# A change to a kernel

A Trainium2 kernel in Tile. Each change is traced through the code before it is run; then its result is given, and at the end why.

## The inputs

From the reference program:

~~~python
D_MODEL = 1024
BATCH = 1
SEQ = 512
DEPTH = 1
CHUNK = 64
N_MEM = 256
EPS = 1e-6
NEG_INF = -1e30
N_NORMS = 6
BRANCH_DIM = D_MODEL // 2
N_BRANCH = 3
HEAD_DIM = 64
A_Q_HEADS = BRANCH_DIM // HEAD_DIM
A_KV_HEADS = 2
A_GROUP = A_Q_HEADS // A_KV_HEADS
A_Q_DIM = A_Q_HEADS * HEAD_DIM
A_KV_DIM = A_KV_HEADS * HEAD_DIM
WINDOW = 128
WINDOW_CHUNKS = WINDOW // CHUNK
ATT_BLOCK = 128
SGU_CHUNK = 128
SGU_GROUPS = 4
SGU_DIM = BRANCH_DIM
SGU_GROUP_DIM = SGU_DIM // SGU_GROUPS
POOL_WINDOWS = (2, 4, 8, 16)
POOL_GROUPS = 4
POOL_DIM = BRANCH_DIM
POOL_GROUP_DIM = POOL_DIM // POOL_GROUPS
IN_SIZES = (A_Q_DIM, A_KV_DIM, A_KV_DIM, SGU_DIM, SGU_DIM, POOL_DIM, N_BRANCH * D_MODEL)
IN_DIM = A_Q_DIM + 2 * A_KV_DIM + 2 * SGU_DIM + POOL_DIM + N_BRANCH * D_MODEL
MEM_HEADS = 4
MEM_HEAD_DIM = 128
MEM_DIM = MEM_HEADS * MEM_HEAD_DIM
D_FF = 4 * D_MODEL
kernel_name = "hybrid_gated_parallel_streaming_trunk"
_drawn_inputs = setup_inputs
def setup_inputs(seed: int = 0) -> dict:
    key = jax.random.key(seed)
    ks = jax.random.split(key, 20)
    f32 = jnp.float32
    def dense(k, shape, fan_in):
        return jax.random.normal(k, shape, f32) * (fan_in ** -0.5)
    return {
        "x": jax.random.normal(ks[0], (BATCH, SEQ, D_MODEL), f32),
        "mem": jax.random.normal(ks[1], (BATCH, N_MEM, D_MODEL), f32),
        "g_norm": 1.0 + 0.1 * jax.random.normal(ks[2], (DEPTH, N_NORMS, D_MODEL), f32),
        "g_mem": 1.0 + 0.1 * jax.random.normal(ks[3], (DEPTH, D_MODEL), f32),
        "w_in": dense(ks[4], (DEPTH, D_MODEL, IN_DIM), D_MODEL),
        "attn_sinks": 0.5 * jax.random.normal(ks[5], (DEPTH, A_Q_HEADS), f32),
        "w_spatial": dense(ks[6], (DEPTH, SGU_GROUPS, SGU_CHUNK, SGU_CHUNK), SGU_CHUNK),
        "b_spatial": 1.0 + 0.1 * jax.random.normal(ks[7], (DEPTH, SGU_GROUPS, SGU_CHUNK), f32),
        "g_sgu": 1.0 + 0.1 * jax.random.normal(ks[8], (DEPTH, SGU_DIM), f32),
        "w_pool": dense(ks[9], (DEPTH, POOL_GROUPS, POOL_GROUP_DIM, POOL_GROUP_DIM), POOL_GROUP_DIM),
        "pool_scale": 1.0 + 0.1 * jax.random.normal(ks[10], (DEPTH, POOL_DIM), f32),
        "w_branch": dense(ks[11], (DEPTH, N_BRANCH, BRANCH_DIM, D_MODEL), BRANCH_DIM),
        "w_out": dense(ks[12], (DEPTH, D_MODEL, D_MODEL), D_MODEL),
        "w_q_mem": dense(ks[13], (DEPTH, D_MODEL, MEM_DIM), D_MODEL),
        "w_kv_mem": dense(ks[14], (DEPTH, D_MODEL, 2 * MEM_DIM), D_MODEL),
        "w_o_mem": dense(ks[15], (DEPTH, MEM_DIM, D_MODEL), MEM_DIM),
        "w_up": dense(ks[16], (DEPTH, D_MODEL, D_FF), D_MODEL),
        "w_down": dense(ks[17], (DEPTH, D_FF, D_MODEL), D_FF),
    }
def setup_inputs(seed=0):
    import zlib
    import numpy as np
    out = dict(_drawn_inputs(seed))
    spreads = {}
    factors = {'attn_sinks': 23.983}
    for name, (base, spread) in spreads.items():
        noise = np.random.default_rng([zlib.crc32(name.encode()), seed]).standard_normal(out[name].shape)
        drawn = base * np.exp(spread * noise) if base else spread * noise
        out[name] = __import__('jax').numpy.asarray(drawn.astype(out[name].dtype))
    for name, factor in factors.items():
        out[name] = (out[name] * factor).astype(out[name].dtype)
    return out
~~~

## The kernel

This version passes the check below. Parts that the changes do not touch are left out, as marked.

~~~python
import math
from contextlib import ExitStack
import numpy as np
import concourse.bass as bass
import concourse.tile as tile
from concourse import mybir
from concourse._compat import with_exitstack
F32 = mybir.dt.float32
F32R = mybir.dt.float32r
AF = mybir.ActivationFunctionType
ALU = mybir.AluOpType
AX = mybir.AxisListType
P = 128
D = 1024
S = 512
NT = S // P
KD = D // P
HALF = 256
M = 256
EPS = 1e-6
NEG = -8e30
NSLOT, NHALF, NBIG = 29, 9, 8
# ... lines 23 to 27 left out
UPK, UP0 = 4, 6
NPAIR = 4
# ... lines 30 to 35 left out
T_GATE = T_PC + 4
T_BR = T_GATE + 24
T_OUT = T_BR + 12
T_QM = T_OUT + 8
T_KM = T_QM + 4
T_VM = T_KM + 4
T_OM = T_VM + 4
T_UP = T_OM + 4
T_DN = T_UP + 32
START = (T_K, T_V, T_Q)
N_W = T_DN + 32
C_ID, C_MA, C_M0, C_RC = 0, 128, 384, 640
C_N = 656
# ... lines 49 to 55 stand in the diff
    sl = ctx.enter_context(tc.tile_pool(name="sl", bufs=1))
    pp = ctx.enter_context(tc.tile_pool(name="pp", bufs=8, space=bass.MemoryType.PSUM))
    cs = per.tile([P, C_N], F32, name="cs")
    vc = per.tile([P, V_N], F32, name="vc")
    ident = cs[:, C_ID:C_ID + P]
    ones = per.tile([P, 1], F32, name="ones")
    mhalf = per.tile([P, 4], F32, name="mhalf")
    nc.vector.memset(ones, 1.0)
    nc.vector.memset(mhalf, -0.5)
    def slot(name, dt=F32, shape=None):
        return sl.tile(shape or [P, S], dt, name=name, tag="slot", bufs=NSLOT)
    late = []
    def half(name):
        return late[0].tile([P, HALF], F32, name=name, tag="half", bufs=NHALF)
    def tiny(name):
        return sl.tile([P, 4], F32, name=name, tag=name, bufs=3)
    def pair(name, shape=None):
        return slot(name + "h", F32R, shape), slot(name + "l", F32R, shape)
    def pair_of(pool, name):
        return tuple(pool.tile([P, S], F32R, name=name + z, tag="act", bufs=2 * KD) for z in "hl")
    def bank(name="ps"):
        return pp.tile([P, 512], F32, name=name, tag="ps")
    keep = tc.keep_in_program_order
    def mm(*args, **kw):
        keep(nc.tensor.matmul(*args, **kw))
    def turn(o, i):
        keep(nc.tensor.transpose(o, i, ident))
    wdma = {}
    nparts = [0]
    def parts_of(name, shape=None):
        nparts[0] += 1
        pool, n = (late[0], NMORE) if late and nparts[0] % 4 == 0 else (wp, NRING)
        return tuple(pool.tile(shape or [P, 1024], F32R, name=f"w{c}{name}", tag=f"w{c}", bufs=n) for c in ("hi", "lo"))
    def wraw(i):
        return wp.tile([P, 1024], F32, name=f"wraw{i}", tag="wraw", bufs=2)
    def wtiles(i):
        return wraw(i), *parts_of(i)
    def wtile(i, fence=()):
        raw, hi, lo = wtiles(i)
        wdma[i] = nc.sync.dma_start(raw, wst[i]).ins
        with ExitStack() as c:
            for ins in fence:
                c.enter_context(tc.issue_after(ins))
            split(hi, lo, raw)
        return hi, lo
    def after(i, dst, src):
        with tc.issue_after(wdma[i]):
            nc.sync.dma_start(dst, src)
    def free(ins):
        return ins
    def split(hi, lo, src, order=free):
        return (order(nc.scalar.copy(hi, src)).ins,
                order(nc.vector.tensor_tensor(lo, src, hi.bitcast(F32), op=ALU.subtract)).ins)
    def split_scaled(hi, lo, src, g, order=free):
        order(nc.scalar.activation(hi, src, AF.Identity, scale=g))
        order(nc.vector.scalar_tensor_tensor(lo, src, g, hi.bitcast(F32), op0=ALU.mult, op1=ALU.subtract))
    def mm3(o, a, b, first, last):
        mm(o, lhsT=a[0], rhs=b[0], start=first, stop=False)
        mm(o, lhsT=a[0], rhs=b[1], start=False, stop=False)
        mm(o, lhsT=a[1], rhs=b[0], start=False, stop=last)
    def blk(w, j, n=P):
        return tuple(z[:, j * n:(j + 1) * n] for z in w)
    def cut(act, lo, hi):
        return tuple(z[:, lo:hi] for z in act)
    def halfcut(hf):
        return hf * HALF, (hf + 1) * HALF
    def gemm(w, act, j0, nk, ps, lo=0, hi=S):
        for k in range(nk):
            mm3(ps, blk(w, j0 + k), cut(act[k], lo, hi), k == 0, k == nk - 1)
    def sqacc(sacc, src, first, n, eng=None, order=free):
        if first:
            order(nc.scalar.activation(sacc, src, AF.Square))
        else:
            sq = half("sq") if n == HALF else slot("sq")
            order(nc.scalar.activation(sq, src, AF.Square))
            order((eng or nc.vector).tensor_tensor(sacc, sacc, sq, op=ALU.add))
    class Rstd:
        def __init__(self, sacc, n, dim=D):
            self.t = n // P
            ps = bank()
            for i in range(self.t):
                mm(ps[:, i:i + 1], lhsT=sacc[:, i * P:(i + 1) * P], rhs=ones, start=True, stop=True)
            ms, self.rs = tiny("ms"), sl.tile([P, 4], F32, name="rs", tag="rs", bufs=4)
            nc.vector.tensor_scalar(ms[:, :self.t], ps[:, :self.t], 1.0 / dim, EPS, op0=ALU.mult, op1=ALU.add)
            nc.gpsimd.tensor_tensor(self.rs[:, :self.t], ms[:, :self.t], mhalf[:, :self.t], op=ALU.pow)
        def spread(self):
            ps = bank()
            for i in range(self.t):
                mm(ps[:, i * P:(i + 1) * P], lhsT=self.rs[:, i:i + 1].broadcast_to([P, P]), rhs=ident,
                   start=True, stop=True)
            return ps[:, :self.t * P]
        def copied(self):
            n = self.t * P
            t = half("rb") if n == HALF else slot("rb")
            self.end = nc.vector.tensor_copy(t, self.spread()).ins
            return t
    with ExitStack() as c1:
        a = c1.enter_context(tc.tile_pool(name="a", bufs=1))
        def whole(name, dt=F32, shape=None):
            return a.tile(shape or [P, 4, HALF], dt, name=name, tag="s", bufs=8)
        rows2 = [a.tile([P, 2, S], F32, name=f"xr{i}", tag="wq", bufs=4) for i in range(4)]
        prob = {0: whole("s0")}
        warm, ps = slot("warm"), bank()
        nc.vector.memset(warm, 0.0)
        nc.scalar.activation(warm[:, P:2 * P], warm[:, :P], AF.Identity)
        for _ in range(WARM):
            mm(ps[:, :P], lhsT=warm[:, :P], rhs=warm[:, :P], start=True, stop=True)
        x0 = [slot(f"x0_{k}") for k in range(KD)]
        xg = [pair(f"xg{k}") for k in range(KD)]
# ... lines 165 to 190 left out
        def block(i, w=None, fence=()):
            ps = bank()
            gemm(w or wtile(i, fence), xg, 0, KD, ps)
            return ps
# ... lines 195 to 227 left out
        def products(n):
            ks = max(n - 1, 0) * P
# ... lines 230 to 238 left out
        def scores(i):
# ... lines 240 to 244 left out
            mx, ng, es, den, rd = (tiny(z) for z in ("mx", "ng", "es", "den", "rd"))
# ... lines 246 to 257 left out
        def normalised(i):
            es, den, rd = stats[i]
# ... lines 260 to 264 left out
        def turned(i):
            n, h = units[i]
            ptr[i] = tuple(whole(f"t{i}{z}", F32R, [P, 2, S]) for z in "hl")
            for kb in range(2 if n else 1):
                pt = bank()
# ... lines 270 to 272 left out
        def mixed(i):
            n, h = units[i]
            r = slice(h * 64, (h + 1) * 64)
            ks = max(n - 1, 0)
            po = bank()
# ... lines 278 to 319 left out
        for i in range(len(units) + LAG):
# ... lines 321 to 332 left out
            if i == 0:
                pt = bank()
# ... lines 335 to 358 left out
        nc.gpsimd.tensor_tensor(rsv, msv, mhalf, op=ALU.pow)
        def sub(o, p, q):
            nc.vector.tensor_tensor(o, p, q, op=ALU.subtract)
        def add(o, p, q):
            nc.vector.tensor_tensor(o, p, q, op=ALU.add)
        def mul(o, p, q):
            nc.vector.tensor_tensor(o, p, q, op=ALU.mult)
# ... lines 366 to 370 left out
        xs = {i: tuple(whole(f"x{i}{z}", F32R) for z in "hl") for i in (5, 7, 6, 3)}
        def quarters(j):
            lo, hi = rows2[j], rows2[2 + j]
# ... lines 374 to 398 left out
        wq, sg, acc, pss = {}, {}, {}, {}
        def quarter(n, ab, of="wq"):
# ... lines 401 to 411 left out
        def gready(n, i):
            if i == 1:
                src = wq[0]
            if i == 5:
                for pp in range(2):
                    add(wq[0][pp], wq[0][pp], wq[1][pp])
                src = wq[0]
            if i == 2:
                src = wq[2] = quarter(n, 2, "raw")
            if i == 6:
                src = wq[0]
            if i == 7:
                src = wq[1]
            if i == 4:
                for pp in range(2):
                    add(wq[0][pp], wq[0][pp], wq[2][pp])
                src = wq[0]
            if i == 3:
                src = quarter(n, 3, "raw")
            ws = []
# ... lines 432 to 473 left out
        def bunit(n, cc, t, ws):
# ... lines 475 to 477 left out
            if n == 0:
                acc[t, cc] = slot(f"acc{t}{cc}")
                nc.scalar.copy(acc[t, cc], ps)
            else:
                z = sg[t, cc]
                mul(z, z, ps)
                add(acc[t, cc], acc[t, cc], z)
        def bready(n, cc):
            return [wtile(T_BR + 4 * n + 2 * cc + p) for p in range(2)]
        def spatial():
            yb = quad("ybh"), quad("ybl")
            ys[1] = each(yb)
            for g in range(4):
                ps = bank()
                for n in range(NT):
                    mm(ps[:, n * P:(n + 1) * P], lhsT=vn[n][:, g * P:(g + 1) * P], rhs=wsT[:, g, :], start=True, stop=True)
                t = slot(f"sp{g}")
                nc.vector.tensor_tensor(t.rearrange("p (n i) -> p n i", n=NT), ps.rearrange("p (n i) -> p n i", n=NT),
                                        bsp[:, g:g + 1, :].broadcast_to([P, NT, P]), op=ALU.add)
                mul(t, t, u[:, g, :])
                split(*ys[1][g], t)
        def pooled():
            ps = [bank() for _ in range(4)]
            for g in range(4):
                mm(ps[g], lhsT=wpool[:, g, :], rhs=c[:, g, :], start=True, stop=True)
            yc = quad("ych"), quad("ycl")
            ys[2] = each(yc)
            for g in range(4):
                split_scaled(*ys[2][g], ps[g], vc[:, V_PS + g:V_PS + g + 1])
        mg = []
        def merged(hf):
            if not mg:
                mg.extend(pair(f"mg{k}") for k in range(KD))
            for k in range(0, KD, 2):
                pt = bank()
                for kk2 in range(2):
                    for tb in range(2):
                        turn(pt[:, kk2 * HALF + tb * P:kk2 * HALF + (tb + 1) * P],
                             acc[2 * hf + tb, k // 4][:, (k % 4 + kk2) * P:(k % 4 + kk2 + 1) * P])
                for kk2 in range(2):
                    split(*cut(mg[k + kk2], *halfcut(hf)), pt[:, kk2 * HALF:(kk2 + 1) * HALF])
        G = [1, 5, 2, 6, 7, 4, 3]
        steps = [("B", 0, 0), ("B", 0, 1), ("S",), ("P",)] + [("G", 0, i) for i in G] + [("G", 1, i) for i in G] + [
            ("B", 1, 0), ("B", 1, 1)] + [("G", 2, i) for i in G] + [("E", 0), ("E", 1)]
        got = {}
        def prepare(st):
            if st == ("B", 0, 1):
                quarters(0)
                for t in range(NT):
                    nc.vector.scalar_tensor_tensor(vn[t], vn[t], rsv[:, t:t + 1], gsg, op0=ALU.mult, op1=ALU.mult)
            if st == ("S",):
                quarters(1)
                gathered(0)
            if st[0] == "B":
                return bready(*st[1:])
            if st[0] == "G":
                return gready(*st[1:])
            if st[0] == "E":
                return bready(2, st[1])
        for n in range(-2, len(steps)):
            if n + 2 < len(steps):
                got[n + 2] = prepare(steps[n + 2])
            if n < 0:
                continue
            st = steps[n]
            if st[0] == "B":
                for t in range(NT):
                    bunit(*st[1:], t, got[n])
            if st[0] == "S":
                spatial()
            if st[0] == "P":
                pooled()
            if st[0] == "G":
                gproduct(*st[1:], got[n])
        e = got[len(steps) - 2], got[len(steps) - 1]
        for t in range(NT):
            for cc in range(2):
                bunit(2, cc, t, e[cc])
# ... lines 556 to 612 stand in the diff
        mt = {}
        def fetched(k):
            mt[k] = half(f"mt{k}")
            nc.gpsimd.dma_start(mt[k], memT[k * P:(k + 1) * P, :])
        def memory(k):
            if k + 4 < KD:
                fetched(k + 4)
            split_scaled(*mx[k], mt[k], vc[:, V_GM + k:V_GM + k + 1])
# ... lines 621 to 761 stand in the diff
        rel = {}
        def relu2(ps, i, lo, hi):
            g, a, j = i // 8, i % 8 // 4, i % 4
            if (g, a) not in rel:
                rel[g, a] = f.tile([P, NPAIR, S], F32, name=f"r{g}{a}", tag="r", bufs=2)
            z = rel[g, a][:, j, lo:hi]
            nc.scalar.activation(z, ps[:, :hi - lo], AF.Relu)
            nc.scalar.activation(z, z, AF.Square)
        def whole(name):
            return f.tile([P, 1024], F32, name=name, tag="q", bufs=8)
        qs = {}
        def loads(g, *quarters):
            for ab in quarters:
                for pp in range(2):
                    i = T_DN + 8 * g + 4 * ab[0] + 2 * ab[1] + pp
                    qs[g, ab, pp] = whole(f"q{ab[0]}{ab[1]}")
# ... lines 778 to 796 stand in the diff
            relu2(ps, j, 0, HALF)
        loads(0, (0, 0), (0, 1))
# ... lines 799 to 822 stand in the diff
            relu2(ps, i, 0, S)
        acc, sums = {}, {}
        def sub(o, p, q):
            nc.vector.tensor_tensor(o, p, q, op=ALU.subtract)
        def add(o, p, q):
            nc.vector.tensor_tensor(o, p, q, op=ALU.add)
        def halves(g, a):
            return rel[g, a][:, :, :HALF], rel[g, a][:, :, HALF:]
        def parts(src, name):
            act = parts_of(f"a{name}", [P, NPAIR, HALF])
            split(*act, src)
            return act
        def ready(g, i):
            def q(ab, pp):
                return qs[g, ab, pp]
            def new(name):
                sums[g, name] = f.tile([P, NPAIR, HALF], F32, name=name, tag="s", bufs=2)
                return sums[g, name]
            def plus(ab, of):
                for pp in range(2):
                    nc.gpsimd.dma_start(q(ab, pp), wst[T_DN + 8 * g + 4 * of[0] + 2 * of[1] + pp],
                                        accum_op=ALU.add)
            a0, a1 = halves(g, 0)
            if i == 1:
                first, second = a0, (0, 0)
            if i == 7:
                first, second = new("s3"), (0, 1)
                sub(first, a0, a1)
            if i > 1 and i != 7:
                b0, b1 = halves(g, 1)
            if i == 5:
                first, second = new("s1"), (0, 0)
                sub(first, b1, a1)
            if i == 6:
                first, second = new("s2"), (0, 0)
                add(first, sums[g, "s1"], a0)
            if i == 4:
                first, second = b1, (0, 0)
            if i == 3:
                first, second = sums[g, "s2"], (1, 1)
                sub(first, first, b0)
            if i == 2:
                first, second = b0, (1, 0)
            act, ws = parts(first, i), []
# ... lines 867 to 872 left out
            return act, ws
        def product(g, i, act, ws):
            for tb in range(2):
                ps = bank()
                for j in range(NPAIR):
                    mm3(ps, tuple(z[:, j, tb * P:(tb + 1) * P] for z in act), cut(ws[j // 2], j % 2 * 512, j % 2 * 512 + 512),
                        j == 0, j == NPAIR - 1)
                if g == 0:
                    acc[i, tb] = (slot(f"m{i}{tb}") if i not in (1, 7) else
                                  f.tile([P, S], F32, name=f"m{i}{tb}", tag="m", bufs=4))
                    nc.scalar.copy(acc[i, tb], ps)
                else:
                    add(acc[i, tb], acc[i, tb], ps)
        RESULT = {(0, 0): 2, (0, 1): 3, (1, 0): 4, (1, 1): 7}
        def combine():
            for tb in range(2):
                p = {n: acc[n, tb] for n in range(1, 8)}
                add(p[2], p[2], p[1])
# ... lines 891 to 896 left out
        xt, gy = {}, []
        def down(a, act, ws):
            for t in range(NT):
                hf, tb = divmod(t, 2)
                got, ms = [], None
                for lo, hi in ((0, 512), (512, 768), (768, 1024)) if a and t == NT - 1 else ((0, 512), (512, 1024)):
                    n, c = hi - lo, lo // 512
                    ps = bank()[:, :n]
                    for j in range(4):
                        x2 = cut(act[j], t * P, (t + 1) * P) if a else tuple(z[:, j, tb * P:(tb + 1) * P] for z in act[hf])
                        mm3(ps, x2, cut(ws[j], lo, hi), j == 0, j == 3)
                    yv = acc[RESULT[hf, c], tb][:, lo - 512 * c:hi - 512 * c]
# ... lines 909 to 915 stand in the diff
                            nc.vector.tensor_scalar_add(m2, s2, EPS)
                        else:
                            add(m2, s2, ms)
                        got.append((lo, hi, yv, yg))
                        ms = m2
# ... lines 921 to 932 stand in the diff
                steps += [("U", u - 4), ("U", u - 3), ("M", g, 1), ("U", u - 2), ("U", u - 1), ("M", g, 7)]
            steps += [("U", u), ("M", g, 5), ("U", u + 1), ("M", g, 6), ("U", u + 2), ("M", g, 4), ("U", u + 3),
                      ("M", g, 3), ("M", g, 2)]
        steps += [("C",)] + [("U", i) for i in range(28, 32)] + [("D", 0), ("D", 1)]
        def prepare(st):
            if st[0] == "U":
                return wtile(T_UP + st[1])
            if st[0] == "D":
                a = st[1]
                if a == 0:
                    gy.extend(slot(f"gy{c}") for c in range(2))
                    for c in range(2):
                        nc.sync.dma_start(gy[c], rows[0:1, 1032 + c * 512:1032 + (c + 1) * 512].broadcast_to([P, 512]))
                if a == 0:
                    act = [tuple(f.tile([P, NPAIR, HALF], F32R, name=f"e{c}", tag="q", bufs=8) for c in "hl")
                           for _ in range(2)]
                    for z, src in zip(act, halves(3, a)):
                        split(*z, src)
                else:
                    act = [pair(f"e{j}") for j in range(4)]
                    for j in range(4):
                        split(*act[j], rel[3, a][:, j, :])
                ws = [wtile(T_DN + 24 + 4 * a + j) for j in range(4)]
                if a == 0:
                    for t in range(NT):
                        xt[t] = whole(f"xt{t}")
                        nc.sync.dma_start(xt[t], xd[t * P:(t + 1) * P, :])
                return act, ws
            if st[0] == "M":
                g, i = st[1:]
                if st[1:] == (0, 1):
                    loads(0, (1, 1), (1, 0))
                got = ready(g, i)
                if i == 4 and g < 2:
                    loads(g + 1, (0, 0), (0, 1))
                if i == 2 and g < 2:
                    loads(g + 1, (1, 1), (1, 0))
                return got
        got = {}
        for n in range(-2, len(steps)):
            if n >= 0 and steps[n] == ("D", 0):
                got[n + 1] = prepare(steps[n + 1])
            if n + 2 < len(steps) and n + 2 != len(steps) - 1:
                got[n + 2] = prepare(steps[n + 2])
# ... lines 977 to 985 stand in the diff
            elif st[0] == "C":
                combine()
            else:
                down(st[1], *got.pop(n))
def _stationary(w, cols):
    k = w.shape[0] // P
    return [np.ascontiguousarray(w[:, c].reshape(k, P, P).transpose(1, 0, 2)).reshape(P, k * P) for c in cols]
def _stream(w_in, w_branch, w_out, w_q_mem, w_kv_mem, w_o_mem, w_up, w_down):
    r = np.arange
    blocks = lambda o, n: [r(o + i * P, o + (i + 1) * P) for i in range(n)]
# ... lines 996 to 1002 stand in the diff
    t += _stationary(w_in, blocks(768, 4))
    t += _stationary(w_in, blocks(1792, 4))
    for n in range(3):
        w = w_in[:, 2304 + n * D:2304 + (n + 1) * D]
        t += [two(w, 4 * a + 2 * p, c) for a in range(2) for c in range(2) for p in range(2)]
    for n in range(3):
        wb = w_branch[n]
# ... lines 1010 to 1020 stand in the diff
    return np.stack(t)
def _constants():
    c = np.zeros((P, C_N), np.float32)
    c[:, C_ID:C_ID + P] = np.eye(P)
    q = np.arange(P)[:, None] // 64
    k = np.arange(256)[None, :] // 64
    c[:, C_MA:C_MA + 256] = np.where((k <= q + 2) & (k >= q), 0.0, NEG)
    c[:, C_M0:C_M0 + 256] = np.where(k <= q, 0.0, NEG)
    c[:, C_RC:C_RC + 16] = 1.0 / (np.arange(16) + 1.0)
    return c
def kernel(**inputs):
    import concourse.bacc as bacc
    from concourse.bass_utils import run_bass_kernel_spmd
    v = {k: np.asarray(a) for k, a in inputs.items()}
    cols = lambda a: a.reshape(-1, P).T
# ... lines 1036 to 1048 stand in the diff
    nc = bacc.Bacc("TRN2", target_bir_lowering=False, num_devices=1)
    args = [nc.dram_tensor(k, a.shape, mybir.dt.from_np(a.dtype), kind="ExternalInput").ap()
            for k, a in arrays.items()]
    args.append(nc.dram_tensor("out", (S, D), F32, kind="ExternalOutput").ap())
    with tile.TileContext(nc) as tc:
        trunk(tc, *args)
    r = run_bass_kernel_spmd(nc, [arrays], core_ids=[0])
    return r.results[0]["out"][None]
~~~

## The check

Each version is built for the chip and then run in the instruction-level simulator with its race detector on. The run must end, and the outputs must be finite and agree with the reference within bounds. A version can fail by a data race, a semaphore race, a deadlock, NaN or inf, wrong values, a read of memory that it has not written, or a refusal by the build. The simulator fills memory that was never written with NaN and refuses most reads of bytes that still belong to an earlier tile. Tile gives a tile its slot at its first write; tiles of one tag take their slots in the order in which the code first writes them, while other ready work may be reordered; a deadlock over slots is found when the kernel is built. The race detector takes semaphore waits and drains, with what follows from them, as order. Queue order serves between TensorE's matmuls and transposes, except in the row-tile case below; on another engine it does not order a compute instruction's write after an earlier compute instruction's read, whatever the distance. It also counts as data races, when nothing orders them, two engines on one PSUM bank and 32-partition quadrant, reads included; two matmuls from different row tiles of one tiling mode into one bank and quadrant; and two Pool instructions in which different Q7 cores both read or both write the same 16 partitions, the cores being counted from each operand's start partition. A wait on an engine's compute instruction covers its earlier compute instructions. Most reads of SBUF or PSUM bytes last written under another tensor's name are refused, padding included.

## Change 1, to the kernel above

~~~diff
--- before.py
+++ after.py
@@ -49,7 +49,7 @@
 V_G, V_GM, V_PS = 0, 48, 56
 V_N = 60
 @with_exitstack
-def trunk(ctx: ExitStack, tc: tile.TileContext, xT, memT, wst, cst, vec, rows, wsp, wpl, out):
+def trunk(ctx: ExitStack, tc: tile.TileContext, xT, xt0, memT, wst, cst, vec, rows, wsp, wpl, out):
     nc = tc.nc
     per = ctx.enter_context(tc.tile_pool(name="per", bufs=1))
     wp = ctx.enter_context(tc.tile_pool(name="wp", bufs=1))
@@ -556,57 +556,40 @@
                 if (t, cc) == (2, 0):
                     merged(0)
     late.append(ctx.enter_context(tc.tile_pool(name="late", bufs=1)))
-    x = [slot(f"x{k}") for k in range(KD)]
-    for k in range(KD):
-        after(T_BR + 9, x[k], xT[k * P:(k + 1) * P, :])
+    x = [[slot(f"x{t}{c}") for c in range(2)] for t in range(NT)]
+    for t in range(NT):
+        for c in range(2):
+            after(T_BR + 9, x[t][c], xt0[t * P:(t + 1) * P, c * 512:(c + 1) * 512])
     def gvec(i, k):
         return vc[:, V_G + i * KD + k:V_G + i * KD + k + 1]
-    class Boundary:
-        def __init__(self, big, w0, act, nk, gi, xg):
-            self.big, self.w0, self.act, self.nk, self.gi, self.xg = big, w0, act, nk, gi, xg
-            self.ws, self.yg, self.sa, self.sb, self.r, self.rb, self.rx = ({} for _ in range(7))
-        def block(self, hf, d0, d1):
-            nk, per = self.nk, KD // self.nk
-            for d in range(d0, d1):
-                if hf == 0 and d % per == 0:
-                    self.ws[d // per] = wtile(self.w0 + d // per)
-                if d == 0:
-                    self.sa[hf] = half("sa")
-                if d % 4 == 0:
-                    self.yg[hf, d // 4] = self.big(f"yg{hf}{d}")
-            pss = {d: bank() for d in range(d0, d1)}
-            for ks in ((0, nk - 1), (nk - 1, nk)):
-                for d in range(d0, d1):
-                    for k in range(*ks):
-                        mm3(pss[d][:, :HALF], blk(self.ws[d // per], (d % per) * nk + k),
-                            cut(self.act[k], *halfcut(hf)), k == 0, k == nk - 1)
-            for d in range(d0, d1):
-                ps = pss[d][:, :HALF]
-                sqacc(self.sa[hf], ps, d == 0, HALF)
-                nc.scalar.activation(self.yg[hf, d // 4][:, d % 4, :], ps, AF.Identity, scale=gvec(self.gi, d))
-        def gemm(self, hf, d0=0, d1=KD):
-            for d in range(d0, d1, 2):
-                self.block(hf, d, d + 2)
-        def sums(self, hf):
-            self.r[hf] = Rstd(self.sa[hf], HALF)
-        def norm(self, hf, d0=0, d1=KD):
-            lo, hi = halfcut(hf)
-            if d0 == 0:
-                self.rb[hf] = self.r[hf].spread()
-                self.sb[hf] = half("sb")
-            rb = self.rb[hf]
-            for d in range(d0, d1):
-                yg, xs = self.yg[hf, d // 4][:, d % 4, :], x[d][:, lo:hi]
-                nc.vector.tensor_tensor(yg, yg, rb, op=ALU.mult)
-                nc.vector.tensor_tensor(xs, xs, yg, op=ALU.add)
-                split_scaled(*cut(self.xg[d], lo, hi), xs, gvec(self.gi + 1, d))
-                sqacc(self.sb[hf], xs, d == 0, HALF, nc.gpsimd)
-        def xsums(self, hf):
-            self.rx[hf] = Rstd(self.sb[hf], HALF)
+    def rstd(ss):
+        ms, rs = tiny("rm")[:, 0:1], tiny("rr")[:, 0:1]
+        nc.vector.scalar_tensor_tensor(ms, ss[:, 0:1], EPS, ss[:, 1:2], op0=ALU.add, op1=ALU.add)
+        nc.gpsimd.tensor_tensor(rs, ms, mhalf[:, 0:1], op=ALU.pow)
+        return rs
+    def squares(ss, c, src):
+        nc.scalar.activation(slot("sq"), src, AF.Square, scale=1.0 / 32, accum_out=ss[:, c:c + 1])
+    def residual(t, ss, yg):
+        rs = rstd(ss)
+        for c in range(2):
+            nc.vector.scalar_tensor_tensor(x[t][c], yg[c], rs, x[t][c], op0=ALU.mult, op1=ALU.add)
+        ss = tiny("sx")
+        for c in range(2):
+            squares(ss, c, x[t][c])
+        return rstd(ss)
+    def by_channel(hf, dst, gi):
+        for k in range(0, KD, 2):
+            pt = bank()
+            for j in range(2):
+                for tb in range(2):
+                    turn(pt[:, j * HALF + tb * P:j * HALF + (tb + 1) * P],
+                         x[2 * hf + tb][k // 4][:, (k % 4 + j) * P:(k % 4 + j + 1) * P])
+            for j in range(2):
+                split_scaled(*cut(dst[k + j], *halfcut(hf)), pt[:, j * HALF:(j + 1) * HALF], gvec(gi, k + j))
     with ExitStack() as c2:
         m = c2.enter_context(tc.tile_pool(name="m", bufs=1))
-        def big(name, dt=F32):
-            return m.tile([P, 4, HALF], dt, name=name, tag="big", bufs=NBIG)
+        def big(name, dt=F32, shape=None):
+            return m.tile(shape or [P, 4, HALF], dt, name=name, tag="big", bufs=NBIG)
         ssm = half("ssm")
         mh = [(big(f"mh{i}", F32R), big(f"ml{i}", F32R)) for i in range(2)]
         mx = [tuple(z[:, k % 4, :] for z in mh[k // 4]) for k in range(KD)]
@@ -621,141 +604,133 @@
             sqacc(ssm, mt[k], k == 0, M, nc.gpsimd)
         for k in range(4):
             fetched(k)
+        def grow(name, at):
+            g = big(name, F32, [P, 1024])
+            nc.sync.dma_start(g, rows[0:1, at:at + 1024].broadcast_to([P, 1024]))
+            return g
+        g1, ygs, sss, rx = grow("g1", 2056), {}, {}, {}
+        wout = {}
+        yg0 = [big(f"yg{i}", F32, [P, 2, S]) for i in range(2)]
+        def projected(c, t):
+            ps = bank()
+            for k in range(KD):
+                mm3(ps, cut(mg[k], t * P, (t + 1) * P), blk(wout[c, k // 2], k % 2, 512), k == 0, k == KD - 1)
+            if c == 0:
+                sss[t] = tiny("sy")
+            squares(sss[t], c, ps)
+            ygs[t, c] = slot("yg") if c else yg0[t // 2][:, t % 2, :]
+            mul(ygs[t, c], ps, g1[:, c * 512:(c + 1) * 512])
+            if c:
+                rx[t] = residual(t, sss[t], (ygs[t, 0], ygs[t, 1]))
         xm = [pair_of(m, f"xm{k}") for k in range(KD)]
-        first = Boundary(big, T_OUT, mg, KD, 1, xm)
-        for d in range(0, KD, 2):
-            first.gemm(0, d, d + 2)
-            if d == 0:
-                merged(1)
-            memory(d)
-            memory(d + 1)
-        first.gemm(1, 0, 2)
-        first.sums(0)
-        first.gemm(1, 2, 4)
-        first.norm(0, 0, 4)
+        for c in range(2):
+            for p in range(4):
+                wout[c, p] = wtile(T_OUT + 4 * c + p)
+            for t in range(NT):
+                projected(c, t)
+                if (c, t) == (0, 0):
+                    merged(1)
+                memory(4 * c + t)
         rm = Rstd(ssm, M)
-        first.gemm(1, 4, 6)
-        first.norm(0, 4, 8)
-        first.gemm(1, 6, 8)
+        by_channel(0, xm, 2)
+        km = [pair(f"km{h}", [P, 2, M]) for h in range(2)]
         rbm = rm.copied()
-        qm = [pair(f"qm{h}") for h in range(4)]
-        wqm, rbx = [wtile(T_QM + h) for h in range(4)], {}
-        def qsplit(hf, h, ps):
-            t = half("qt")
-            nc.vector.tensor_tensor(t, ps[:, :HALF], rbx[hf], op=ALU.mult)
-            split(*cut(qm[h], *halfcut(hf)), t)
-        pss = [bank() for _ in range(4)]
-        for k in range(KD):
-            for h in range(4):
-                mm3(pss[h][:, :HALF], blk(wqm[h], k), cut(xm[k], 0, HALF), k == 0, k == KD - 1)
-            if k == 1:
-                first.sums(1)
-            if k == 2:
-                first.xsums(0)
-            if k == 4:
-                first.norm(1)
-        rbx[0] = first.rx[0].copied()
-        for h in range(4):
-            qsplit(0, h, pss[h])
-        km = [pair(f"km{h}", [P, 2, M]) for h in range(2)]
         def keys(h):
             ps = bank()
             gemm(wtile(T_KM + h), mx, 0, KD, ps[:, :M], 0, M)
             t = half("kt")
             nc.vector.tensor_tensor(t, ps[:, :M], rbm, op=ALU.mult)
             split(*(z[:, h % 2, :] for z in km[h // 2]), t)
+        for h in range(3):
+            keys(h)
+        by_channel(1, xm, 2)
+        keys(3)
+        sc = 1.0 / math.sqrt(128.0)
+        qm, vm, om = {}, {}, {}
+        wvm, sx, ptm = [], {}, {}
+        rsc = [per.tile([P, NT], F32, name=f"rsc{i}") for i in range(2)]
+        for t in range(NT):
+            for z, f in zip(rsc, (sc, -sc)):
+                nc.vector.tensor_scalar_mul(z[:, t:t + 1], rx[t], f)
+        def act(name, shape=None, dt=F32R):
+            return m.tile(shape or [P, S], dt, name=name, tag="act", bufs=2 * KD)
         def queries(h):
             ps = bank()
-            gemm(wqm[h], xm, 0, KD, ps[:, :HALF], HALF, S)
-            if h == 0:
-                rbx[1] = first.rx[1].copied()
-            qsplit(1, h, ps)
-        vm, wvm = [pair(f"vm{t}") for t in range(2)], []
-        pvm = {}
-        def values(t, k0, k1):
+            gemm(wtile(T_QM + h), xm, 0, KD, ps)
+            qm[h] = pair(f"qm{h}")
+            split(*qm[h], ps)
+        def mscores(t, hp):
+            sx[t, hp] = bank()
+            for j in range(2):
+                h = 2 * hp + j
+                mm3(sx[t, hp][:, j * 256:(j + 1) * 256], cut(qm[h], t * P, (t + 1) * P),
+                    tuple(z[:, j, :] for z in km[hp]), True, True)
+        def softmax(t, hp):
+            ng, den, rd = (tiny(z)[:, 0:2] for z in ("ng", "den", "rd"))
+            ps = sx[t, hp].rearrange("p (j k) -> p j k", j=2)
+            s = sx[t, hp] = act(f"sx{t}{hp}", [P, 2, M], F32) if hp else slot(f"sx{t}{hp}", F32, [P, 2, M])
+            nc.vector.tensor_reduce(ng, ps, op=ALU.max, axis=AX.X)
+            nc.vector.tensor_scalar_mul(ng, ng, rsc[1][:, t:t + 1])
+            for j in range(2):
+                nc.scalar.activation(s[:, j, :], ps[:, j, :], AF.Exp, bias=ng[:, j:j + 1], scale=rsc[0][:, t:t + 1],
+                                     accum_out=den[:, j:j + 1])
+            nc.vector.reciprocal(rd, den)
+            mul(s, s, rd.unsqueeze(2).broadcast_to([P, 2, M]))
+        def values(t):
             if not wvm:
                 wvm.extend(wtile(T_VM + i) for i in range(4))
-            if k0 == 0:
-                pvm[t] = bank()
-            for k in range(k0, k1):
-                mm3(pvm[t], cut(mx[k], t * P, (t + 1) * P), blk(wvm[k // 2], k % 2, 512), k == 0, k == KD - 1)
-            if k1 == KD:
-                split_scaled(*vm[t], pvm[t], rm.rs[:, t:t + 1])
-        sc = 1.0 / math.sqrt(128.0)
-        om = [pair(f"om{h}") for h in range(4)]
-        sx, ptm, omend = {}, {}, {}
-        def mscores(t):
-            sx[t] = [bank() for _ in range(2)]
-            for h in range(4):
-                mm3(sx[t][h // 2][:, h % 2 * 256:(h % 2 + 1) * 256], cut(qm[h], t * P, (t + 1) * P),
-                    tuple(z[:, h % 2, :] for z in km[h // 2]), True, True)
-        def softmax(t):
-            ng, den, rd = tiny("ng"), tiny("den"), tiny("rd")
-            for hp in range(2):
-                ps = sx[t][hp].rearrange("p (j k) -> p j k", j=2)
-                hs = slice(2 * hp, 2 * hp + 2)
-                s = sx[t][hp] = slot(f"sx{t}{hp}", F32, [P, 2, 256])
-                nc.vector.tensor_reduce(ng[:, hs], ps, op=ALU.max, axis=AX.X)
-                nc.vector.tensor_scalar_mul(ng[:, hs], ng[:, hs], -sc)
-                for j in range(2):
+            ps = bank()
+            for k in range(KD):
+                mm3(ps, cut(mx[k], t * P, (t + 1) * P), blk(wvm[k // 2], k % 2, 512), k == 0, k == KD - 1)
+            vm[t] = pair(f"vm{t}")
+            split_scaled(*vm[t], ps, rm.rs[:, t:t + 1])
+        def mturned(hp):
+            for j in range(2):
+                for kb in range(2):
+                    pt = bank()
+                    for t in range(NT):
+                        turn(pt[:, t * P:(t + 1) * P], sx[t, hp][:, j, kb * P:(kb + 1) * P])
                     h = 2 * hp + j
-                    nc.scalar.activation(s[:, j, :], ps[:, j, :], AF.Exp, bias=ng[:, h:h + 1], scale=sc,
-                                         accum_out=den[:, h:h + 1])
-                nc.vector.reciprocal(rd[:, hs], den[:, hs])
-                nc.vector.tensor_tensor(s, s, rd[:, hs].unsqueeze(2).broadcast_to([P, 2, 256]), op=ALU.mult)
-        def mturned(t):
-            hf, tt = divmod(t, 2)
-            if tt == 0:
-                ptm[hf] = [(big(f"pmh{hf}{kb}", F32R), big(f"pml{hf}{kb}", F32R)) for kb in range(2)]
+                    ptm[h, kb] = tuple(z(f"p{h}{kb}{i}") for i, z in enumerate([lambda n: slot(n, F32R)] * 2 if hp else [act] * 2))
+                    split(*ptm[h, kb], pt)
+        def mmixed(h):
+            po = bank()
             for kb in range(2):
-                pt = bank()
-                for h in range(4):
-                    turn(pt[:, h * P:(h + 1) * P], sx[t][h // 2][:, h % 2, kb * P:(kb + 1) * P])
-                split(*(z[:, :, tt * P:(tt + 1) * P] for z in ptm[hf][kb]), pt.rearrange("p (h i) -> p h i", h=4))
-        def mmixed(hf):
-            for h in range(4):
-                po = bank()
-                for kb in range(2):
-                    mm3(po[:, :HALF], cut(vm[kb], h * P, (h + 1) * P), tuple(z[:, h, :] for z in ptm[hf][kb]),
-                        kb == 0, kb == 1)
-                omend[hf] = split(*cut(om[h], *halfcut(hf)), po[:, :HALF])
+                mm3(po, cut(vm[kb], h * P, (h + 1) * P), ptm[h, kb], kb == 0, kb == 1)
+            om[h] = act(f"om{h}h"), act(f"om{h}l")
+            split(*om[h], po)
+        for hp in range(2):
+            for h in (2 * hp, 2 * hp + 1):
+                queries(h)
+            for t in range(NT):
+                mscores(t, hp)
+            for t in range(NT):
+                softmax(t, hp)
+        values(0)
+        mturned(0)
+        values(1)
+        for h in range(2):
+            mmixed(h)
+        mturned(1)
+        for h in range(2, 4):
+            mmixed(h)
+        g3, rx3 = grow("g3", 3080), {}
         xf = [pair(f"xf{k}") for k in range(KD)]
-        second = Boundary(big, T_OM, om, 4, 3, xf)
-        for h in range(4):
-            keys(h)
-            if h == 2:
-                first.xsums(1)
-        queries(0)
-        queries(1)
-        mscores(0)
-        softmax(0)
-        queries(2)
-        queries(3)
-        mscores(1)
-        softmax(1)
-        values(0, 0, 8)
-        mturned(0)
-        values(1, 0, 4)
-        mturned(1)
-        values(1, 4, 8)
-        mscores(2)
-        mmixed(0)
-        softmax(2)
-        mscores(3)
-        softmax(3)
-        second.gemm(0, 0, 4)
-        mturned(2)
-        second.gemm(0, 4, 6)
-        mturned(3)
-        second.gemm(0, 6, 8)
-        mmixed(1)
-        second.sums(0)
-        second.gemm(1, 0, 2)
-        second.norm(0, 0, 1)
-        for d in range(2, KD, 2):
-            second.gemm(1, d, d + 2)
-            second.norm(0, d - 1, d + 1)
-        second.norm(0, 7, 8)
+        wom = [wtile(T_OM + i) for i in range(4)]
+        omend = {}
+        for t in range(NT):
+            ss, ps, yg = tiny("sy"), [bank() for _ in range(2)], big(f"yo{t}", F32, [P, 2, S])
+            for hs in ((0, 3), (3, 4)):
+                for c in range(2):
+                    for h in range(*hs):
+                        mm3(ps[c], cut(om[h], t * P, (t + 1) * P), blk(wom[2 * c + h // 2], h % 2, 512), h == 0, h == 3)
+            for c in range(2):
+                squares(ss, c, ps[c])
+                omend[t] = nc.vector.tensor_tensor(yg[:, c, :], ps[c], g3[:, c * 512:(c + 1) * 512], op=ALU.mult).ins
+            rx3[t] = residual(t, ss, (yg[:, 0, :], yg[:, 1, :]))
+            if t == 2:
+                pass
+        by_channel(0, xf, 4)
     with ExitStack() as c3:
         f = c3.enter_context(tc.tile_pool(name="f", bufs=1))
         dr = c3.enter_context(tc.tile_pool(name="dr", bufs=1, space=bass.MemoryType.DRAM))
@@ -778,19 +753,14 @@
                     wdma[i] = nc.sync.dma_start(qs[g, ab, pp], wst[i]).ins
                     if ab == (0, 1):
                         nc.gpsimd.dma_start(qs[g, ab, pp], wst[i + 4], accum_op=ALU.add)
-        wup = [wtile(T_UP + i, omend[0 if i < 2 else 1]) for i in range(UP0)]
+        wup = [wtile(T_UP + i) for i in range(UP0)]
         pss = [bank() for _ in range(UPK)]
         for k in range(KD):
             for j in range(UPK):
                 mm3(pss[j][:, :HALF], blk(wup[j], k), cut(xf[k], 0, HALF), k == 0, k == KD - 1)
-            if k == 2:
-                second.sums(1)
-            if k == 3:
-                second.xsums(0)
-            if k == 4:
-                second.norm(1)
         for i in range(UPK):
             relu2(pss[i], i, 0, HALF)
+        by_channel(1, xf, 4)
         for j in range(UPK, UP0):
             ps = bank()
             gemm(wup[j], xf, 0, KD, ps[:, :HALF], 0, HALF)
@@ -799,24 +769,15 @@
         for j in range(UP0):
             ps = bank()
             gemm(wup[j], xf, 0, KD, ps[:, :HALF], HALF, S)
-            if j == 0:
-                second.xsums(1)
             relu2(ps, j, HALF, S)
-        rq = [per.tile([P, 4], F32, name=f"rq{hf}") for hf in range(2)]
-        rq32 = [per.tile([P, 4], F32, name=f"rqs{hf}") for hf in range(2)]
-        for hf in range(2):
-            r = second.rx[hf].rs[:, :2]
-            nc.vector.tensor_tensor(rq[hf][:, :2], r, r, op=ALU.mult)
-            nc.vector.tensor_scalar_mul(rq32[hf][:, :2], rq[hf][:, :2], 1.0 / 32)
         xd = dr.tile([S, D], F32, name="xd")
-        def xturned(t):
-            xs = whole(f"xs{t}")
+        for t in range(NT):
             for c in range(2):
-                pt = bank()
-                for j in range(4):
-                    turn(pt[:, j * P:(j + 1) * P], x[4 * c + j][:, t * P:(t + 1) * P])
-                nc.scalar.copy(xs[:, c * 512:(c + 1) * 512], pt)
-            nc.sync.dma_start(xd[t * P:(t + 1) * P, :], xs)
+                nc.sync.dma_start(xd[t * P:(t + 1) * P, c * 512:(c + 1) * 512], x[t][c])
+        rq, rq32 = (per.tile([P, NT], F32, name=z) for z in ("rq", "rq32"))
+        for t in range(NT):
+            nc.vector.tensor_tensor(rq[:, t:t + 1], rx3[t], rx3[t], op=ALU.mult)
+        nc.vector.tensor_scalar_mul(rq32, rq, 1.0 / 32)
         def up(i, w):
             ps = bank()
             gemm(w, xf, 0, KD, ps)
@@ -909,7 +870,7 @@
                     add(yv, yv, ps)
                     if a:
                         s2, m2 = tiny("s2")[:, 0:1], tiny("m2")[:, 0:1]
-                        nc.scalar.activation(slot("sq")[:, :n], yv, AF.Square, scale=rq32[hf][:, tb:tb + 1], accum_out=s2)
+                        nc.scalar.activation(slot("sq")[:, :n], yv, AF.Square, scale=rq32[:, t:t + 1], accum_out=s2)
                         yg = slot("yg")[:, :n]
                         nc.vector.tensor_tensor(yg, yv, gy[c][:, lo - 512 * c:hi - 512 * c], op=ALU.mult)
                         if ms is None:
@@ -921,12 +882,12 @@
                 if a:
                     rs, rr = tiny("rst")[:, 0:1], tiny("rr")[:, 0:1]
                     nc.gpsimd.tensor_tensor(rs, ms, mhalf[:, 0:1], op=ALU.pow)
-                    nc.vector.tensor_tensor(rr, rs, rq[hf][:, tb:tb + 1], op=ALU.mult)
+                    nc.vector.tensor_tensor(rr, rs, rq[:, t:t + 1], op=ALU.mult)
                     for lo, hi, yv, yg in got:
                         nc.vector.scalar_tensor_tensor(yv, yg, rr, xt[t][:, lo:hi], op0=ALU.mult, op1=ALU.add)
                         if hi % 512 == 0:
                             nc.sync.dma_start(out[t * P:(t + 1) * P, hi - 512:hi], acc[RESULT[hf, hi // 512 - 1], tb])
-        steps = [("X", 0), ("X", 1), ("U", 6), ("M", 0, 1), ("X", 2), ("U", 7), ("X", 3), ("M", 0, 7)]
+        steps = [("U", 6), ("M", 0, 1), ("U", 7), ("M", 0, 7)]
         for g in range(3):
             u = 8 * g + 8
             if g:
@@ -977,9 +938,7 @@
             if n < 0:
                 continue
             st = steps[n]
-            if st[0] == "X":
-                xturned(st[1])
-            elif st[0] == "U":
+            if st[0] == "U":
                 up(st[1], got.pop(n))
             elif st[0] == "M":
                 product(st[1], st[2], *got.pop(n))
@@ -996,7 +955,6 @@
     heads = [np.concatenate([r(b * 64, b * 64 + 64), r((4 + b) * 64, (4 + b) * 64 + 64)]) for b in range(4)]
     moving = lambda w: [np.ascontiguousarray(w[2 * i * P:2 * (i + 1) * P].reshape(2, P, 512).transpose(1, 0, 2))
                         .reshape(P, 1024) for i in range(4)]
-    pairs = lambda t: [np.concatenate(t[i:i + 2], axis=1) for i in range(0, len(t), 2)]
     two = lambda w, k, c: np.concatenate([w[(k + j) * P:(k + j + 1) * P, c * 512:(c + 1) * 512] for j in range(2)], axis=1)
     t = _stationary(w_in, heads + blocks(512, 2))
     t += moving(w_in[:, 1280:1792])
@@ -1010,11 +968,11 @@
         if n == 0:
             wb = wb[np.concatenate(heads)]
         t += [two(wb, 2 * p, c) for c in range(2) for p in range(2)]
-    t += _stationary(w_out, blocks(0, 8))
+    t += [two(w_out, 2 * p, c) for c in range(2) for p in range(4)]
     t += _stationary(w_q_mem, blocks(0, 4))
     t += _stationary(w_kv_mem, blocks(0, 4))
     t += moving(w_kv_mem[:, 512:])
-    t += pairs(_stationary(w_o_mem, blocks(0, 8)))
+    t += [two(w_o_mem, 2 * p, c) for c in range(2) for p in range(2)]
     t += _stationary(w_up, blocks(0, 32))
     t += [two(w_down, 8 * g + 4 * a + 2 * p, c) for g in range(3) for a in range(2) for c in range(2) for p in range(2)]
     t += [w_down[i * P:(i + 1) * P] for i in range(24, 32)]
@@ -1036,13 +994,14 @@
     w = {k: v[k][0] for k in ("w_in", "w_branch", "w_out", "w_q_mem", "w_kv_mem", "w_o_mem", "w_up", "w_down")}
     arrays = {
         "xT": np.ascontiguousarray(v["x"][0].T),
+        "xt0": np.ascontiguousarray(v["x"][0]),
         "memT": np.ascontiguousarray(v["mem"][0].T),
         "wst": _stream(**w),
         "cst": _constants(),
         "vec": np.ascontiguousarray(np.concatenate(
             [cols(v["g_norm"][0]), cols(v["g_mem"][0]), cols(v["pool_scale"][0])], axis=1)),
         "rows": np.concatenate([v["attn_sinks"][0], v["b_spatial"][0].reshape(-1), v["g_sgu"][0],
-                                v["g_norm"][0, 5]])[None, :],
+                                v["g_norm"][0, 5], v["g_norm"][0, 1], v["g_norm"][0, 3]])[None, :],
         "wsp": np.ascontiguousarray(v["w_spatial"][0].transpose(2, 0, 1)),
         "wpl": np.ascontiguousarray(v["w_pool"][0].transpose(1, 0, 2)),
     }
~~~

### Trace

1. Hunks in diff order.
- `trunk` takes `xt0`, a DRAM copy of x by rows.
- `x` becomes eight `slot` tiles `x[t][c]`, [P, 512], loaded from `xt0`. `Boundary` goes; `rstd`, `squares`, `residual` and `by_channel` arrive, with tags `rm`, `rr`, `sx`, `sy` (tiny, `bufs=3`) and `sq`, `yg` (tag `slot`, 29).
- `big` takes a shape; tag `big`, 8 buffers.
- The first boundary becomes `projected(c, t)`; the memory attention is recast by head pairs (tags `act`, `slot`); the output projection runs by row blocks with `g3`, `yo{t}`, `rx3`.
- The f section loses the fences, the second half's norms and `xturned`; x goes straight to `xd`; `rq`, `rq32` become [P, 4] over t.
- `down` indexes `rq` by t; steps ("X", ...) go.
- The host side reorders `w_out` and `w_o_mem`, drops `pairs`, adds `xt0` and extends `rows`.

2. Host indices. `rows` holds 8 + 512 + 512 = 1032 values, then norm 5 to 2056, norm 1 to 3080, norm 3 to 4104. `grow("g1", 2056)` and `grow("g3", 3080)` start at the right places. `w_out` yields 2 × 4 = 8 tiles, matching `T_QM = T_OUT + 8`. `w_o_mem` yields 4, matching `T_UP = T_OM + 4`. In tile `T_OUT + 4 * c + p`, block j holds input rows (2p + j)·128 and columns c·512, and `blk(wout[c, k // 2], k % 2, 512)` reads exactly that. `arrays` puts `xt0` second, as the signature does. This closes.

3. Arithmetic of the new norm. `squares` uses scale 1/32, so each element contributes y²/1024. `rstd` adds columns 0 and 1 and EPS, giving the mean square over 1024 plus EPS, then the power -0.5. `residual` forms yg·rs + x. The queries stay unscaled by rx, but `rsc` puts sc·rx[t] into the exponent and -sc·rx[t] into its bias. rx is positive, so the maximum is unaffected. Values agree with the old form.

4. Legality of the new operands. `squares` is a ScalarE read of PSUM with an SBUF output and accumulator. `mul(ygs[t, c], ps, g1[...])` has one PSUM input on VectorE. The power runs on GpSimd with SBUF tiles only; the Trainium skill's PSUM page bars GpSimd from PSUM, and `ms` and `mhalf` are both SBUF. `by_channel` transposes two 256-column halves into one 512-column bank. All close.

5. `big` capacity. mh and ml are 4, `g1` 1, `yg0` 2: 7 of 8. Later `g3` and `yo0` to `yo3` need 5 in turn; by then `g1` and `yg0` have been read for the last time and mx ends with `values(1)`. [P, 1024] and [P, 2, 512] are the same 4 KiB as [P, 4, 256]. This closes.

6. `slot` capacity at the boundary. x 8 and mg 16 make 24; the four acc tiles of t = 2, 3 still wait for `merged(1)`: 28. `slot("sq")` of `projected(0, 0)` is the 29th. It has no reader and frees at once. After `merged(1)` the acc tiles go, leaving 24 plus sq and yg. This closes on count.

7. Tag `rr`, three slots. Is `rx[t]` for four t too many? Tiles in order: rs0, rx0, rs1, rx1, rs2, rx2, rs3, rx3. When rs3 is due, rx0, rx1 and rx2 hold all three. Their readers are `nc.vector.tensor_scalar_mul(z[:, t:t + 1], rx[t], f)`, written into `rsc` in pool `per`. Those depend on rx[t] alone and on no later tile, so they may be brought forward and free the slot. The same goes for `rx3`, whose reader writes `rq` in `per`. No cycle is forced here.

8. Tag `sy`, three slots. The lines are `if c == 0: sss[t] = tiny("sy")`, `squares(sss[t], c, ps)`, and at c == 1 `rx[t] = residual(t, sss[t], ...)`. `tiny` gives `tag=name, bufs=3`. The loops are c outer, t inner. By hand:
- (0,0): sss[0] first written, slot 1.
- (0,1): sss[1], slot 2.
- (0,2): sss[2], slot 3.
- (0,3): sss[3] needs a fourth.
Each of the first three is also written in column 1 at c == 1 and then read by `rstd(ss)`. None can be released before its c == 1 trip.

9. Can the c == 1 trip be brought forward, as in step 7? The reader of sss[0] needs `squares(sss[0], 1, ps)` of `projected(1, 0)`. Its matmuls follow those of (0,3) in the kept TensorE order. That is no obstacle in itself: (0,3)'s bank merely stays held by the blocked activation, one of 8 banks, and (1,0) takes another.

The activation does more than accumulate: `nc.scalar.activation(slot("sq"), src, AF.Square, ..., accum_out=ss[:, c:c + 1])` also makes the first write to a new tile of tag `slot`. The `sq` of (0,3) precedes the `sq` of (1,0) in the code. Tiles of one tag are first written in code order, so the activation of (1,0) cannot go before that of (0,3).

10. The cycle follows. The activation of (0,3) waits for an `sy` slot. The earliest slot frees after `rstd(sss[0])`, which waits for the activation of (1,0). That one waits for the first write of the earlier `sq` tile, which is made by the activation of (0,3). sss[1] and sss[2] are further on in the same order, so they offer no way out. Reordering on VectorE or GpSimd does not touch this loop.

11. The second boundary, for contrast: `ss = tiny("sy")` is taken per t, and both columns are written and read within the same trip, so one or two slots suffice. The attention's `ng`, `den`, `rd` likewise live only inside one `softmax`. Only the first boundary holds four.

12. Attention capacity. xm fills all 16 `act` buffers; `sx{t}1` comes after `queries(2)` and `queries(3)`, xm's last readers, so it waits only for earlier work. In `slot`, x 8, km 4, qm 8, the four `sx{t}0`: 24 of 29, with qm's first pair freed by `mscores`. No further cycle appears.

13. The forecast. Values, operands and the other tags hold; `rr` is tight but has movable readers. The fault at `sy` is independent of schedule: four live tiles on `bufs=3`, with the freeing activation ordered behind the blocked one through tag `slot`. It should surface while the build allocates slots, as a deadlock, before anything runs.

Verdict before the run: it deadlocks (chance of passing: 4 in 100).

### Result

The version deadlocked.

~~~text
DeadlockException: Deadlock detected!
Tile sy_3041 (needed by I-3043, InstActivation from kernel.py::571) is waiting for a slot of tag 'sy' (without tag= or offset=, a tile's tag is its name) of pool 'sl' (bufs=3); all of that tag's slots are held by sy_2899, sy_2969, sy_3005.
Tile wraw72_3798 (needed by I-3801, InstDMACopy from kernel.py::95) is waiting for a slot of tag 'wraw' of pool 'wp' (bufs=2); all of that tag's slots are held by wraw70_3786, wraw71_3792.
Tile whi70_3787 (needed by I-3790, InstTensorCopy from kernel.py::107) is waiting for a slot of tag 'whi' of pool 'wp' (bufs=6); all of that tag's slots are held by whi62_3512, whi63_3547, whi64_3650, whi66_3326, whi67_3361, whi68_3396.
If the tiles on a line above must be live at the same time, raise bufs= for their tag or give some of them another tag.
  line 1012, in kernel: with tile.TileContext(nc) as tc:
~~~

## Trying a fix

Steps 8 to 10 found this fault. `sy_3041`, needed by the activation I-3043, is `sss[3]`; `sy_2899`, `sy_2969` and `sy_3005` are `sss[0]` to `sss[2]`, holding all of `bufs=3`. The `wraw` and `whi` lines are later weight loads stalled behind it. Four row blocks need four slots.

~~~diff
--- before.py
+++ after.py
@@ -617,5 +617,5 @@
                 mm3(ps, cut(mg[k], t * P, (t + 1) * P), blk(wout[c, k // 2], k % 2, 512), k == 0, k == KD - 1)
             if c == 0:
-                sss[t] = tiny("sy")
+                sss[t] = sl.tile([P, 4], F32, name="sy0", tag="sy0", bufs=NT)
             squares(sss[t], c, ps)
             ygs[t, c] = slot("yg") if c else yg0[t // 2][:, t % 2, :]
~~~

With tag `sy0` and NT = 4 buffers, each of the four sums keeps its slot until its second column is written and read; the `sq` order then holds nobody up. The second boundary keeps its own `sy`. The cost is a few small [P, 4] buffers. Remaining risks are faults that the deadlock hid: `rr` with three slots depends on its readers being brought forward, `slot` reaches 29 of 29, and the values have not been run. Chance of passing: 77 in 100.

The patched version passed the check.

The run confirms that four slots for the column sums of the first boundary remove the deadlock, and that nothing it hid fails the check; the patched version was not run on a chip. The patch cures the fault. It keeps the row-block order of the change and gives up no overlap, only the space of four small tiles, since the second boundary keeps `sy`. A larger `bufs` for `sy` itself would be another place to mend.

## Why change 1 failed

Tiles of one tag are first written in code order, and a slot frees only after the last use of its tile. A statistic filled over two outer trips therefore needs a slot for each row block, unless the instructions that finish and read an earlier block's tile can run before the later block's tile is first written. The order of first writes comes from the check. The message names the holders of `sy` but does not print the second link, the one through `slot("sq")`; that link is read from the code.

In the first kernel `tiny` also had three slots, but `Boundary` kept its running sums in `half` tiles, and `rs` had `bufs=4`.

On a chip. The build stops while the instructions are being ordered, so no program exists and nothing reaches a chip.

The trace in hindsight. Steps 8 to 10 decided it, and both runs bear them out: the build stopped at the fourth `sy` tile, and one more slot than `tiny` gives was enough. Step 7 holds as well. The patched version leaves `rr` at three slots and still builds, so the readers of `rx` and `rx3` can be brought forward. Steps 5, 6 and 12 count `big`, `slot` and `act`; the pass shows that no deadlock lies behind them, although it does not prove each count. Step 6 in particular counts only printed holders of `slot`; the lines that allocate `sg` are left out.

To carry over. When a loop is turned so that a per-row statistic is filled over two outer trips, count how many of its tiles live at once against the tag's `bufs`, and check whether the instruction that would free one must wait for the blocked one, for example because it first-writes a tile of another tag behind it.
